# A change to a kernel

A Trainium2 kernel in Tile. Each change is traced through the code before it is run; then its result is given, and at the end why.

## The inputs

From the reference program:

~~~python
D_MODEL = 1024
BATCH = 1
SEQ = 512
DEPTH = 2
GRID_W = 64
CTX_LEN = 256
HEAD_DIM = 64
ATTN_W = D_MODEL // 2
N_Q_HEADS = ATTN_W // HEAD_DIM
N_KV_HEADS = max(1, N_Q_HEADS // 4)
GQA_GROUP = N_Q_HEADS // N_KV_HEADS
KV_W = N_KV_HEADS * HEAD_DIM
ROPE_AXIS_DIM = HEAD_DIM // 2
ROPE_THETA = 10000.0
Q_BLOCK = 128
FOURIER_W = D_MODEL // 4
FOURIER_GROUPS = 4
FOURIER_GROUP_DIM = FOURIER_W // FOURIER_GROUPS
HYENA_W = D_MODEL - ATTN_W - FOURIER_W
HYENA_BANDS = 16
HYENA_EMB = 1 + 2 * HYENA_BANDS
HYENA_FILTER_W = 64
HYENA_FAST_DECAY = 0.3
HYENA_SLOW_DECAY = 1.5
HYENA_TARGET = 1e-2
MIX_W = ATTN_W + FOURIER_W + HYENA_W
Q0 = 0
K0 = ATTN_W
V0 = K0 + KV_W
F0 = V0 + KV_W
H0 = F0 + FOURIER_W
IN_W = H0 + 3 * HYENA_W
D_FF = int(math.ceil(8 * D_MODEL / 3 / 128)) * 128
NORM_EPS = 1e-6
kernel_name = 'hybrid_attn_fourier_hyena_dit'
~~~

The reference program's inputs, by name, type and shape:

~~~text
x: float32 [1, 512, 1024]
c: float32 [1, 1024]
ctx: float32 [1, 256, 1024]
c_ctx: float32 [1024]
w_mod: float32 [2, 1024, 6144]
b_mod: float32 [2, 6144]
g_pre_mix: float32 [2, 1024]
g_post_mix: float32 [2, 1024]
g_pre_ffn: float32 [2, 1024]
g_post_ffn: float32 [2, 1024]
w_in: float32 [2, 1024, 1792]
g_q: float32 [2, 64]
g_k: float32 [2, 64]
w_fourier: float32 [2, 256, 256]
w_hy_conv: float32 [2, 3, 768]
b_hy_conv: float32 [2, 768]
hy_w1: float32 [2, 33, 64]
hy_b1: float32 [2, 64]
hy_fr1: float32 [2, 64]
hy_w2: float32 [2, 64, 64]
hy_b2: float32 [2, 64]
hy_fr2: float32 [2, 64]
hy_w3: float32 [2, 64, 512]
hy_bias: float32 [2, 256]
w_out: float32 [2, 1024, 1024]
w_up: float32 [2, 1024, 5632]
w_ffn_conv: float32 [2, 3, 5632]
b_ffn_conv: float32 [2, 5632]
w_down: float32 [2, 2816, 1024]
~~~

## The kernel

This version passes the check below. Parts that the changes do not touch are left out, as marked.

~~~python
import math
from contextlib import nullcontext
import concourse.bass as bass
import concourse.tile as tile
from concourse import mybir
from concourse.masks import make_identity
F32 = mybir.dt.float32
F32R = mybir.dt.float32r
I32 = mybir.dt.int32
AF = mybir.ActivationFunctionType
ALU = mybir.AluOpType
AX = mybir.AxisListType
PSUM = bass.MemoryType.PSUM
DRAM = bass.MemoryType.DRAM
P = 128
D = 1024
KD = 8
L = 512
C = 256
HD = 64
NH = 8
NKV = 2
DFF = 2816
MF = DFF // P
EPS = 1e-6
TWO_PI = 2.0 * math.pi
ROUND = 12582912.0
CW1 = 6.28125
CW2 = float(TWO_PI - CW1)
PI_LO = 3.1415925
V_BMOD, V_GPM, V_GPF, V_FCW, V_FCB, V_HCW, V_HCB, V_HB = 0, 48, 56, 64, 196, 240, 258, 264
V_N = 266
class Stream:
    def __init__(self, name, T, idx):
        self.name, self.T, self.NT, self.idx = name, T, T // P, idx
def f32(ap):
    return ap.bitcast(F32)
def tok(ap):
    return ap.rearrange("p (a t) -> p a t", t=256)
C512, C256, CTR, CF512 = 0.216, 0.109, 0.109, 0.86
BUFS = {"M": 27, "T": 5, "Q": 3, "L": 3, "Wr": 2, "Wh": 4, "Wl": 4, "Wm": 3}
RT = True
Z = {'go_mod00': 1.0, 'go_norm_c': 0.3, 'go_hyp_c': 0.5, 'go_kvf_c': 0.5, 'go_q_c': 0.5, 'go_out_c': 1.0, 'go_ffn_c': 0.1, 'go_ffn': [0.1, 0.1], 'SH0': [0.7, 0.7, 0.7, 0.4, 0.5], 'SH1': [0.7, 0.7, 0.7, 0.5, 0.5], 'w_norm_x': 0.0, 'w_attn_c': 0.0, 'w_four_c': 2.0, 'w_norm_cf': 12.0, 'w_gate00': 0.0, 'w_mod_f0': 0.0, 'w_mod10': 8.0, 'w_gate10': 0.0, 'w_mod_f1': 0.0, 'w_taps': 0.0, 'mlat1': 1.0, 'mlat0': 1.2, 'mlat2': 2.0, 'lat': 7.0, 'nt': 0.8, 'nt7': 0.8, 'mg': 2.0, 'hy0': 1.0, 'hy1': 7.0, 'hy2': 14.0, 'tp0': 9.0, 'tp1': 2.5, 'tp2': 1.5, 'tp3': 2.0, 'at0': 1.5, 'at1': 2.0, 'as': 3.5, 'lead': 1, 'wx1': 9.0, 'QK0': [3.0, 7.0, 3.0, 6.0], 'QK1': [5.0, 7.0, 3.0, 6.0], 'TC': [50.0, 10.0, 10.0], 'BG': [0.15, 0.3], 'WN': [9.0, 7.0], 'ND': [3, 4], 'GF': ['Wm', 2.0, 0.0], 'MD': [2, 2, 2, 2], 'DG': [15, 15, 0], 'RC': 3, 'TW': 0.5, 'KE': 4, 'MT': 3, 'PO': [['k', 'f', 'v'], ['f', 'k', 'v']], 'EF': 1, 'E0': 4, 'lane_k': 4, 'el_na': 2, 'el_nx1': 4, 'ec': 3, 'CT': ['T', 'Q', 'T'], 'FX': 1, 'OC': 'qhHkayf'}
NF = 2, 4
OR = "", "hcyqkf"
NC = None, 4
CE = True
CR = "LL"
class Net:
    def __init__(self, tc, I, out, pools):
        self.tc, self.nc, self.I, self.out = tc, tc.nc, I, out
        self.sb, self.psw, self.psn, self.dr = pools
        self.n = 0
        self.now = 0.0
        self.fillers = []
        self.diag, self.root = {}, {}
        self.kp = self.xl = None
        self.X = Stream("x", L, 0)
        self.Cx = Stream("c", C, 1)
    def phase(self, s, g=None):
        pass
    def add(self, name, gen, lane="mod", wait=0.0):
        self.fillers.append([gen, self.now + wait, name, lane])
    def step(self, f):
        self.phase(f[2], f[0])
        try:
            c, w = next(f[0])
        except StopIteration:
            self.fillers.remove(f)
            return
        self.now += c
        f[1] = self.now + w
    def ready(self, skip=None):
        lanes = {skip}
        for f in self.fillers:
            if f[3] not in lanes and f[1] <= self.now:
                return f
            lanes.add(f[3])
    def pump(self, g, skip=None):
        end = self.now + g
        while self.now < end:
            f = self.ready(skip)
            if f is None:
# ... lines 84 to 86 left out
                nxt = [v for k, v in heads.items() if k != skip]
                if not nxt or min(nxt) >= end:
                    self.now = end
                    return
# ... lines 91 to 93 left out
    def after(self, name, gen):
        while any(f[2] == name for f in self.fillers):
            yield 0.0, 1.0
        yield from gen
    def need(self, name):
        lane = [f[3] for f in self.fillers if f[2] == name]
        while any(f[2] == name for f in self.fillers):
            f = next(f for f in self.fillers if f[3] == lane[0])
            self.pump(f[1] - self.now, lane[0])
            self.step(f)
# ... lines 104 to 121 left out
    def nm(self, s):
        self.n += 1
        return f"{s}{self.n}"
    def tl(self, shape, dt, tag, s=None):
        return self.sb.tile(shape, dt, tag=tag, name=self.nm(s or tag), bufs=BUFS.get(tag, 1))
    def M(self, s, dt=F32R):
        return self.tl([P, 1024], dt, "M", s)
    def T(self, cols, s="t", dt=F32, parts=P, tag="T"):
        return self.tl([P, 512], dt, tag, s)[:parts, :cols]
    def Ld(self, cols, s, parts=P):
        return self.tl([P, 1024], F32, "L", s)[:parts, :cols]
    def small(self, s, cols, bufs=4, tag=None):
        return self.sb.tile([P, cols], F32, tag=tag or s, bufs=bufs, name=self.nm(s))
    def pw(self):
        return self.psw.tile([P, 1024], F32, tag="w", name=self.nm("pw"))
    def pn(self):
        return self.psn.tile([P, 512], F32, tag="n", name=self.nm("pn"))
    def split(self, hi, lo, src, el=None):
        nc = self.nc
        r = nc.scalar.copy(hi, src)
        (el or nc.vector).tensor_tensor(lo, src, f32(hi), op=ALU.subtract)
        return r
    def load_w(self, src, shape=None, el=None, tag=None, raw=None):
        shape = shape or [P, 1024]
        r = self.tl(shape, F32, raw or tag or "Wr")
        for i, a in enumerate(src if isinstance(src, list) else [src]):
            self.nc.sync.dma_start(r[:, 2 * i : 2 * i + 2] if isinstance(src, list) else r, a)
        h, lo = self.tl(shape, F32R, tag or "Wh"), self.tl(shape, F32R, tag or "Wl")
        self.split(h, lo, r, el)
        return h, lo
    def mm3(self, ps, l, r, first, last, **kw):
        nc = self.nc
        nc.tensor.matmul(ps, l[0], r[0], start=first, stop=False, **kw)
        nc.tensor.matmul(ps, l[0], r[1], start=False, stop=False, **kw)
        nc.tensor.matmul(ps, l[1], r[0], start=False, stop=last, **kw)
    def rsqrt(self, v, n, v2=0.0):
        nc = self.nc
        c = v.shape[1]
        b = 2 if c == 1 else 1
        x, h, y, t = (self.small(f"rs_{e}", c, 2 * b if e == "y" else b, tag=f"rs_{e}{c}") for e in "xhyt")
        nc.vector.tensor_scalar(x, v, v2, n * EPS, op0=ALU.add, op1=ALU.add)
        magic = 0x5F3759DF + ((n.bit_length() // 2) << 23)
        nc.vector.tensor_scalar(y.bitcast(I32), x.bitcast(I32), -0.5, float(magic), op0=ALU.mult, op1=ALU.add)
        nc.vector.tensor_scalar(h, x, -0.5 / n, None, op0=ALU.mult)
        for _ in range(3):
            if c == 1:
                nc.vector.scalar_tensor_tensor(t, y, y, h, op0=ALU.mult, op1=ALU.mult)
            else:
                nc.vector.tensor_tensor(t, y, y, op=ALU.mult)
                nc.vector.tensor_tensor(t, t, h, op=ALU.mult)
            nc.vector.scalar_tensor_tensor(y, t, 1.5, y, op0=ALU.add, op1=ALU.mult)
        return y
    def rstd(self, ss):
        nc = self.nc
        x, h, y, t = (self.small(f"rd_{e}", 1, 8 if e == "y" else 4) for e in "xhyt")
        nc.vector.tensor_scalar(x, ss[:, 0:1], ss[:, 1:2], EPS, op0=ALU.add, op1=ALU.add)
        nc.scalar.activation(y, x, AF.Sqrt)
        nc.vector.tensor_scalar(h, x, -0.5, None, op0=ALU.mult)
        nc.vector.reciprocal(y, y)
        nc.vector.scalar_tensor_tensor(t, y, y, h, op0=ALU.mult, op1=ALU.mult)
        nc.vector.scalar_tensor_tensor(y, t, 1.5, y, op0=ALU.add, op1=ALU.mult)
        return y
    def sumsq_half(self, s, src, h):
        self.nc.scalar.activation(self.T(512, "junk"), src, AF.Square, scale=1.0 / 32.0, accum_out=s[:, h : h + 1])
    def row_rstd(self, src):
        s = self.small("ss", 2, 6)
        for h in range(2):
            self.sumsq_half(s, src[:, h * 512 : (h + 1) * 512], h)
        return self.rsqrt(s[:, 0:1], 1, s[:, 1:2])
    def rows_rstd(self, xs):
        n = len(xs)
        s = self.small("ssn", 2 * n, 1).rearrange("p (h t) -> p h t", h=2)
        for t, x in enumerate(xs):
            for h in range(2):
                self.nc.scalar.activation(self.T(512, "junk"), x[:, h * 512 : (h + 1) * 512], AF.Square, accum_out=s[:, h, t : t + 1])
        self.nc.vector.tensor_tensor(s[:, 0], s[:, 0], s[:, 1], op=ALU.add)
        return self.rsqrt(s[:, 0], D)
    def const(self, n, shape):
        return self.sb.tile(shape, F32, tag=n, bufs=1, name=n)
    def conds(self):
        nc, t = self.nc, self.const
        cv = t("cv", [P, KD, 2])
        nc.sync.dma_start(cv, self.I["cvec"])
        self.cpad = t("cpad", [P, KD, 32])
        nc.vector.memset(self.cpad, 0.0)
        nc.scalar.activation(self.cpad[:, :, 0:2], cv, AF.Silu)
    def consts(self):
        nc, I, t = self.nc, self.I, self.const
        self.ident = t("ident", [P, P])
        make_identity(nc, self.ident)
        self.vec = []
        for l in range(2):
            v = t(f"vec{l}", [P, V_N])
            nc.sync.dma_start(v, I["vec"][l])
            self.vec.append(v)
        self.ones = t("ones", [P, 1])
        nc.vector.memset(self.ones, 1.0)
    def more_consts(self):
        nc, I, t = self.nc, self.I, self.const
        self.sel = t("sel", [P, 2])
        nc.sync.dma_start(self.sel, I["sel"])
    def mod_load(self, l, b, q, tag="Wm"):
        w = self.tl([P, 4, 256], F32, tag, "wm")
        with self.tc.issue_after(self.xl) if self.xl else nullcontext():
            self.nc.sync.dma_start(w, self.I["w_mod"][l, b, q])
        return w
    def mod_block(self, l, b, out, ahead=None, tag="Wm"):
        nc = self.nc
        ps = self.pn()
        for q in range(4):
            w = ahead[b, q] if ahead else self.mod_load(l, b, q, tag)
            cs = slice(q // 2 * 256, q // 2 * 256 + 256)
            for g in range(4):
                nc.tensor.matmul(ps[32 * g : 32 * g + 32, cs], self.cpad[:, q % 2 * 4 + g, :], w[:, g, :], start=q % 2 == 0, stop=q % 2 == 1, skip_group_check=True)
            if q < 3:
                yield 0.44, self.mlat
        s = self.small("mods", 512, 1)
        self.mods = nc.scalar.copy(s, ps).ins
        out.append(s)
        yield 0.44, Z["mg"]
    def mod_chan(self, l, which, out, ahead=None):
        nc = self.nc
        vec = self.vec[l]
        A = self.small("modA", 16, 3).rearrange("p (k s) -> p k s", s=2)
        B = self.small("modB", 16, 3).rearrange("p (k s) -> p k s", s=2)
        for dst, off in ((B, 0), (A, 1)):
            blk = which * 6 + off * 2
            for h in range(2):
                o = []
                yield from self.mod_block(l, blk + h, o, ahead)
                pt = self.pn()
                for c in range(4):
                    nc.tensor.transpose(pt[:, c * P : (c + 1) * P], o[0][:, c * P : (c + 1) * P], self.ident)
                view = pt.rearrange("p (c g r) -> p c r g", c=4, g=4)[:, :, 0:2, :]
                nc.vector.tensor_reduce(dst[:, 4 * h : 4 * h + 4, :], view, axis=AX.X, op=ALU.add)
                yield 0.44, 0.0
            bias = vec[:, V_BMOD + which * 24 + off * 8 : V_BMOD + which * 24 + off * 8 + 8]
            nc.vector.tensor_tensor(dst, dst, bias.unsqueeze(2).broadcast_to([P, 8, 2]), op=ALU.add)
        g = vec[:, (V_GPF if which else V_GPM) :][:, 0:8].unsqueeze(2).broadcast_to([P, 8, 2])
        nc.vector.scalar_tensor_tensor(A, A, 1.0, g, op0=ALU.add, op1=ALU.mult)
        out[l, which] = (A, B)
    def mod_gate(self, l, which, streams, tag="Wm"):
        nc, I = self.nc, self.I
        G = [self.M("G", F32) for _ in streams]
        for h in range(2):
            o = []
            yield from self.mod_block(l, which * 6 + 4 + h, o, None, tag)
            bb = self.Ld(1024, "bb").rearrange("p (e d) -> p e d", e=2)
            nc.gpsimd.dma_start(bb, I["rows"][l, which, h].partition_broadcast(P))
            for st, g in zip(streams, G):
                ps = self.pn()
                nc.tensor.matmul(ps, self.sel[:, st.idx : st.idx + 1].broadcast_to([P, P]), o[0], start=True, stop=True)
                gh = g[:, h * 512 : (h + 1) * 512]
                nc.vector.tensor_tensor(gh, ps, bb[:, 0], op=ALU.add)
# ... lines 276 to 279 left out
    def norm_diag(self, x, n):
        s = self.small("ss", 2, 6)
        for h in range(2):
            self.sumsq_half(s, x[:, h * 512 : (h + 1) * 512], h)
        dg = self.small("dg", P, 2)
        self.nc.vector.tensor_scalar(dg, self.ident, self.rstd(s), None, op0=ALU.mult)
        self.diag[id(n)] = x, dg
        return n
    def turn(self, ps, n, b):
        nc = self.nc
        x, dg = self.diag.get(id(n), (n, None))
        for k in range(4):
            src = x[:, (4 * b + k) * P : (4 * b + k + 1) * P]
            if dg is None:
                nc.tensor.transpose(ps[:, k * P : (k + 1) * P], src, self.ident)
            else:
                nc.tensor.matmul(ps[:, k * P : (k + 1) * P], src, dg, start=True, stop=True)
        if b:
            self.diag.pop(id(n), None)
    def norm_pre(self, x, n, dve=False, root=False):
        if root:
            s = self.small("ss", 2, 6)
            for h in range(2):
                self.sumsq_half(s, x[:, h * 512 : (h + 1) * 512], h)
# ... lines 304 to 309 left out
        else:
            self.nc.scalar.activation(n, x, AF.Copy, scale=r)
        return n
    def norm_tile(self, st, t, n, AB, el=None, dve=4):
        nc = self.nc
        el = el or nc.gpsimd
        A, B = AB
# ... lines 317 to 321 left out
        if id(n) in self.root:
            dg = self.small("dg", P, 2)
            nc.vector.tensor_scalar(dg, self.ident, self.root.pop(id(n)), None, op0=ALU.mult)
            self.diag[id(n)] = n, dg
        a, ts = t // 2, slice(t % 2 * P, t % 2 * P + P)
        for b in range(2):
            ps = self.pn()
            self.turn(ps, n, b)
            tf = self.T(512, "tf")
            for k in range(4):
                c = slice(k * P, (k + 1) * P)
                a_, b_ = A[:, 4 * b + k, st.idx : st.idx + 1], B[:, 4 * b + k, st.idx : st.idx + 1]
                if k < dve:
                    nc.vector.tensor_scalar(tf[:, c], ps[:, c], a_, b_, op0=ALU.mult, op1=ALU.add)
                else:
                    nc.scalar.activation(tf[:, c], ps[:, c], AF.Identity, scale=a_, bias=b_)
            for i in range(4 // kp):
                j = 4 * b // kp + i
                self.hi = self.split(hi[j][:, a, :, ts], lo[j][:, a, :, ts], tf[:, i * kp * P : (i + 1) * kp * P].rearrange("p (k t) -> p k t", t=P), el).ins
            yield 4 * CTR, Z["nt"]
    def norm_tile7(self, st, t, n, AB):
        nc = self.nc
        A, B = AB
        if t == 0:
            st.S, st.raw = {}, {}
        def put(name, src, el):
            if name not in st.S:
                st.S[name] = tuple(self.M("h").rearrange("p (k t) -> p k t", t=256) for _ in range(2))
            hi, lo = st.S[name]
            ts = slice(t % 2 * P, t % 2 * P + P)
            self.hi = self.split(hi[:, :, ts], lo[:, :, ts], src.rearrange("p (k t) -> p k t", t=P), el).ins
        dst = [n[:, 0:512], n[:, 512:1024]]
        st.raw[t] = dst
        for b in range(2):
            ps = self.pn()
            self.turn(ps, n, b)
            for k in range(4):
                c = slice(k * P, (k + 1) * P)
                a_, b_ = A[:, 4 * b + k, st.idx : st.idx + 1], B[:, 4 * b + k, st.idx : st.idx + 1]
                if k < Z["MD"][t]:
                    self.mod = nc.vector.tensor_scalar(dst[b][:, c], ps[:, c], a_, b_, op0=ALU.mult, op1=ALU.add).ins
                else:
                    nc.scalar.activation(dst[b][:, c], ps[:, c], AF.Identity, scale=a_, bias=b_)
            if t < 2:
                put(("11", "12")[b], dst[b], (nc.gpsimd, nc.vector)[t])
            yield 4 * CTR, Z["nt7"]
        if t < 2:
            return
# ... lines 370 to 380 left out
    def keep_h(self, st):
        for e in range(2):
            for i, t in enumerate(st.hh[e]):
                self.nc.sync.dma_start(self.dr["h"][e, i], f32(t.rearrange("p a k t -> p (a k t)")))
    def fetch_h(self, st):
        st.hh = [[self.M("h") for _ in range(2)] for _ in range(2)]
        for e in range(2):
            for i, t in enumerate(st.hh[e]):
                self.nc.gpsimd.dma_start(t, self.dr["h"][e, i])
        st.h = [tuple(st.hh[e][k // 4].rearrange("p (a k t) -> p a k t", a=1, k=4)[:, :, k % 4, :] for e in range(2)) for k in range(KD)]
    def norm_all(self, st, xt, AB, pre=False):
        if not pre:
            if st is self.X:
                r = self.rows_rstd(xt)
                self.root = {id(x): r[:, t : t + 1] for t, x in enumerate(xt)}
            else:
                for x in xt:
                    self.norm_pre(x, x)
            yield 0.0, self.lat
        for t in range(st.NT):
            yield from self.norm_tile(st, t, xt[t], AB, self.nc.vector if pre else None, Z["el_na"])
# ... lines 402 to 421 left out
    def nat(self, st, a, t):
        return a[:, t // 2, t % 2 * P : t % 2 * P + P]
    def par(self, st, a, t):
        half = st.NT // 2
        par, i = t // half, t % half
        return a[:, i, par:256:2]
    def load_gains(self, l):
        nc, I = self.nc, self.I
        gq = self.tl([P, 4, HD], F32, "gq")
        nc.sync.dma_start(gq, I["gqk"][l].partition_broadcast(P))
        nc.gpsimd.tensor_scalar(gq[:, 0:2], gq[:, 0:2], HD**-0.5, None, op0=ALU.mult)
        self.gq = gq
    def rope_tables(self):
        nc, I = self.nc, self.I
        self.tabs = []
        rc2 = self.tl([P, 2, 2, 4, HD], F32, "L", "rc")
        with self.behind_c():
            nc.gpsimd.dma_start(rc2, I["rope"])
        for e in range(2):
            rc = rc2[:, e]
            tab = self.sb.tile([P, 2, 4, HD], F32, tag="rtab", bufs=2, name=self.nm("rtab"))
            for s in range(2):
                nc.gpsimd.tensor_tensor(tab[:, s], rc[:, s], self.gq[:, 2 * e + s, :].unsqueeze(1).broadcast_to([P, 4, HD]), op=ALU.mult)
            self.tabs.append(tab)
# ... lines 446 to 464 left out
    def head_sumsq(self, dst, ps, n):
        nc = self.nc
        sq = self.T(n, "sq")
        nc.scalar.activation(sq, ps, AF.Square)
        nc.vector.tensor_reduce(dst, sq.rearrange("p (h d) -> p h d", d=HD), axis=AX.X, op=ALU.add)
    def proj_q(self, l, st, late=None, w=None):
        nc = self.nc
        yield from self.proj_acc(st, "w_in_t", l, 0, self.nat, late=late, w=w)
        qraw = [self.M("qraw", F32).rearrange("p (t h d) -> p t h d", t=2, d=HD) for _ in range(st.NT // 2)]
        qss = self.small("qss", st.NT * NH, 1, tag=f"qss{st.name}")
        for t in range(st.NT):
            nc.scalar.copy(qraw[t // 2][:, t % 2], self.acc[t].rearrange("p (h d) -> p h d", d=HD))
            self.head_sumsq(qss[:, t * NH : (t + 1) * NH], self.acc[t], 512)
        self.add("q" + st.name, self.post_q(st, qraw, qss), "qk")
# ... lines 479 to 482 left out
        st.Q = [self.M("Q").rearrange("p (h t) -> p h t", t=st.T) for _ in range(NH // hp)]
# ... lines 484 to 501 left out
    def alloc_kv(self):
        self.KD_ = [self.M("KDup")[:, :768] for _ in range(NKV)]
        self.KL_ = [self.M("KLo")[:, :768] for _ in range(NKV)]
        for h in range(NKV):
            self.nc.gpsimd.memset(f32(self.KL_[h][64 - 64 * h : 128 - 64 * h]), 0.0)
        self.V_ = [self.M("V")[:, :768].rearrange("p (t c) -> p t c", c=P) for _ in range(NKV)]
# ... lines 508 to 515 left out
        def put_k(t):
            ps = self.acc[t]
            nc.scalar.copy(kraw[:, t], ps[:, 0:P].rearrange("p (h d) -> p h d", d=HD))
            self.head_sumsq(kss[:, t * NKV : (t + 1) * NKV], ps[:, 0:P], P)
        def put_v(t):
            for h in range(NKV):
                v = self.V_[h][:, kt0 + t]
                self.split(v[:, 0:HD], v[:, HD:P], self.acc[t][:, P + h * HD : P + (h + 1) * HD])
        def put_f(t):
            if full:
                fv = st.f[t // 2][:, t % 2]
                self.split(fv[:, 0, :], fv[:, 1, :], self.acc[t][:, 256:512])
# ... lines 528 to 532 left out
    def post_k(self, st, kraw, kss, kt0):
# ... lines 534 to 536 left out
        for t in range(st.NT):
            o = self.head_norm_rope(kraw[:, t], NKV, rstd[:, t * NKV : (t + 1) * NKV], 1, t, st is self.X)
            ks = self.sb.tile([P, NKV, 2, HD], F32R, tag="ks", bufs=2, name=self.nm("ks"))
# ... lines 540 to 551 left out
    def conv3(self, dst, ps, w0, w1, w2, b):
        nc = self.nc
        T = dst.shape[1]
        nc.scalar.activation(dst, ps, AF.Identity, scale=w1, bias=b)
        nc.vector.scalar_tensor_tensor(dst[:, 1:T], ps[:, 0 : T - 1], w0, dst[:, 1:T], op0=ALU.mult, op1=ALU.add)
        nc.vector.scalar_tensor_tensor(dst[:, 0 : T - 1], ps[:, 1:T], w2, dst[:, 0 : T - 1], op0=ALU.mult, op1=ALU.add)
# ... lines 558 to 565 left out
        def conv(m, ps):
            cw = [vec[:, V_HCW + 6 * j + m : V_HCW + 6 * j + m + 1] for j in range(3)]
            dst = self.T(st.T, "v") if m >= 4 else (st.x0 + st.u)[m]
            self.conv3(dst, ps, *cw, vec[:, V_HCB + m : V_HCB + m + 1])
            if m >= 4:
                nc.gpsimd.tensor_tensor(st.u[m - 4], st.u[m - 4], dst, op=ALU.mult)
        def weights(m, el=None):
            return self.load_w(self.I["w_in_c"][l, m], [P, KD, P], el)
# ... lines 574 to 610 left out
    def sine(self, a, ps, b, fr):
        nc = self.nc
        T = a.shape[1]
        n = self.T(T, "sn", parts=64)
        nc.vector.tensor_scalar(a, ps, b, fr, op0=ALU.add, op1=ALU.mult)
        nc.vector.tensor_scalar(n, a, 1.0 / TWO_PI, ROUND, op0=ALU.mult, op1=ALU.add)
        nc.vector.tensor_scalar(n, n, -ROUND, None, op0=ALU.add)
        for c in (CW1, CW2):
            nc.vector.scalar_tensor_tensor(a, n, -c, a, op0=ALU.mult, op1=ALU.add)
        nc.vector.tensor_scalar(a, a, PI_LO, -PI_LO, op0=ALU.min, op1=ALU.max)
        nc.scalar.activation(a, a, AF.Sin)
        return a
    def dft(self, key, st, a, ft):
        shape = [P, 2, 2, st.NT // 2, P] if key == "hdft" else [P, 2, 2, st.T // 2]
        t = self.tl(shape, F32R, "L", "dft")
        self.nc.gpsimd.dma_start(t, self.I[f"{key}_{st.name}"][a, ft])
        return [(t[:, w, 0], t[:, w, 1]) for w in range(2)]
    def half2(self, s):
        return self.T(512, s).rearrange("p (s d) -> p s d", s=2)
    def behind_c(self):
        return self.tc.issue_after(self.kp) if self.kp else nullcontext()
    def filter_taps(self, l, st, o):
        nc, I = self.nc, self.I
        half = st.NT // 2
        hw = self.sb.tile([64, 644], F32, tag="hw", bufs=1, name=self.nm("hw"))
# ... lines 636 to 640 left out
        src, w = zT, w1
# ... lines 642 to 675 left out
        ps = self.pn()
# ... lines 677 to 708 left out
    def dft_fwd(self, st, mats, src):
        half = st.NT // 2
        ps = self.pn()
        for par in range(2):
            mat = mats[par]
            for r in range(half):
                self.mm3(ps[:, par * 256 : (par + 1) * 256], (mat[0][:, r, :], mat[1][:, r, :]), src(par * half + r), r == 0, r == half - 1)
        return ps
    def hyena(self, l, st, keep):
# ... lines 718 to 736 left out
        for ft in range(nf):
# ... lines 738 to 743 left out
            U = v4(self.M("U", F32))
# ... lines 745 to 766 left out
        Y = []
        for ft in range(nf):
# ... lines 769 to 775 left out
            F = U
# ... lines 777 to 857 left out
    def scores(self, st, h, t):
        nc = self.nc
        NK = 768 if st is self.X else 256
        kv = h // (NH // NKV)
        hp = 1024 // st.T
        Q = st.Q[h // hp][:, h % hp]
        segs = [(0, 512), (512, 768)] if NK == 768 else [(0, 256)]
        ps = self.pw()
# ... lines 866 to 879 left out
    def attention(self, st):
        nc = self.nc
        NKT = 6 if st is self.X else 2
        T, NT = st.T, st.NT
        st.p, st.den = {}, {}
        todo = [(h, t) for h in range(NH) for t in range(NT)]
        lead = NT + Z["lead"]
        def ahead(n):
            c = 0.0
            for _ in range(n):
                if todo:
                    c += self.scores(st, *todo.pop(0))
            return c
        yield ahead(2), Z["at0"]
        yield ahead(lead - 2), Z["at1"]
        LAG = 2
# ... lines 896 to 928 left out
    def attention_small(self, st):
        nc = self.nc
        T, NT = st.T, st.NT
# ... lines 932 to 934 left out
        for i in range(NH + 2):
            c = 0.0
            if i < NH:
                kv = i // g
                Q = st.Q[i // hp][:, i % hp]
# ... lines 940 to 954 left out
            if 0 <= i - 1 < NH:
                p = ps_.pop(i - 1)
                pt = self.pn()
                for kt in range(NT):
                    for t in range(NT):
                        nc.tensor.transpose(pt[:, (kt * NT + t) * P : (kt * NT + t + 1) * P], p[:, t, kt * P : (kt + 1) * P], self.ident)
                pT = self.M("pT").rearrange("p (e k) -> p e k", e=2)
                self.split(pT[:, 0], pT[:, 1], pt)
                pTs[i - 1] = pT
                c += 4 * CTR
            if i >= 2:
# ... lines 966 to 969 left out
                for kt in range(NT):
                    for e in range(2):
                        nc.tensor.matmul(acc, self.V_[h // g][:, kt], pT[:, e, kt * T : (kt + 1) * T], start=kt == 0 and e == 0, stop=kt == NT - 1 and e == 1)
                for t in range(NT):
                    nc.tensor.matmul(rb[:, t * P : (t + 1) * P], den[:, t : t + 1].broadcast_to([P, P]), self.ident, start=True, stop=True)
                self.head_out(st, h, acc, rb)
                c += 4 * C256 + NT * 0.22
            yield c, Z["as"]
    def head_out(self, st, h, acc, rb):
        nc = self.nc
        b0 = 64 * (h % 2)
        me, ot = slice(b0, b0 + 64), slice(64 - b0, 128 - b0)
        tf, of = self.T(st.T, "tf"), self.T(st.T, "of")
        nc.scalar.copy(tf[me], acc[ot])
        nc.vector.tensor_tensor(of[me], acc[me], tf[me], op=ALU.add)
        nc.vector.tensor_tensor(self.mixf(st, h // 2)[me], of[me], rb[me], op=ALU.mult)
    def mixf(self, st, k):
        n = 1024 // st.T
        if k // n not in st.mix:
            st.mix[k // n] = self.M("mix", F32).rearrange("p (k t) -> p k t", k=n)
        return st.mix[k // n][:, k % n, :]
    def load_r(self, src):
        x = self.M("xr", F32)
        self.nc.sync.dma_start(x, src)
        return x
    def residual(self, st, t, x, ss):
        nc = self.nc
        y = st.y[t]
        r = self.rstd(ss)
        for h in range(2):
            hs = slice(h * 512, (h + 1) * 512)
            nc.vector.scalar_tensor_tensor(y[:, hs], y[:, hs], r, x[:, hs], op0=ALU.mult, op1=ALU.add)
    def mix_out(self, l, st, src, dst, nxt=None):
        nc = self.nc
        T, NT = st.T, st.NT
# ... lines 1005 to 1014 left out
        st.y = [self.M("y", F32) for _ in range(NT)]
        ss = [self.small("ss", 2, 6) for _ in range(NT)]
        G = st.G[0]
        def half(t, ps, h):
            hs = slice(h * 512, (h + 1) * 512)
            self.sumsq_half(ss[t], ps, h)
            nc.vector.tensor_tensor(st.y[t][:, hs], ps, G[:, hs], op=ALU.mult)
        xr = [self.load_r(src[t]) for t in range(NT)]
# ... lines 1023 to 1029 left out
        for t in range(NT):
            ps = self.pn() if t < 2 else self.pw()[:, :512]
            for k in range(KD):
                self.mm3(ps, tuple(self.nat(st, a, t) for a in mx[k]), w[k], k == 0, k == KD - 1)
                if fine and k % 2 and k < KD - 1:
                    yield 6 * C512, 0.0
            half(t, ps, 1)
            self.residual(st, t, xr[t], ss[t])
            nc.sync.dma_start(dst[t], st.y[t])
            if nxt:
                nxt(t, xr[t])
            yield (6 if fine else 24) * C512, 0.0
    def ffn_conv(self, l, m, e, dst, src):
        vec = self.vec[l]
        c = e * MF + m
        cw = [vec[:, V_FCW + 44 * j + c : V_FCW + 44 * j + c + 1] for j in range(3)]
        self.conv3(dst, src, *cw, vec[:, V_FCB + c : V_FCB + c + 1])
    def ffn_down(self, l, st, g, ms, begin, el=None, early=0, mid=None):
        nc = self.nc
        end = ms[-1] == MF - 1
        if begin and st is self.X:
            st.y = [self.M("y", F32) for _ in range(st.NT)]
        wd = {k: self.load_w(self.I["w_down"][l, k], el=nc.gpsimd if el else None) for k in ms}
        if end:
            ss = [self.small("ss", 2, 6) for _ in range(st.NT)]
            xr = [self.load_r(self.src[st.name][t]) for t in range(st.NT)]
        acc = {}
        def add(t, h, ks):
            hs, ts = slice(h * 512, (h + 1) * 512), slice(t * P, (t + 1) * P)
            if (t, h) not in acc:
                if h == 0:
                    acc[t] = self.pw()
                acc[t, h] = acc[t][:, hs]
            for k in ks:
                self.mm3(acc[t, h], (g[k][:, 0, ts], g[k][:, 1, ts]), (wd[k][0][:, hs], wd[k][1][:, hs]), k == ms[0], k == ms[-1])
            yield 3 * len(ks) * C512, 0.0
        for t in range(early):
            for h in range(2):
                yield from add(t, h, ms[:-1])
        for t in range(st.NT):
            y = st.y[t]
            for h in range(2):
                hs = slice(h * 512, (h + 1) * 512)
                yield from add(t, h, ms[-1:] if t < early else ms)
                if end:
                    nc.vector.tensor_tensor(y[:, hs], y[:, hs], acc[t, h], op=ALU.add)
                    self.sumsq_half(ss[t], y[:, hs], h)
                    nc.gpsimd.tensor_tensor(y[:, hs], y[:, hs], st.G[1][:, hs], op=ALU.mult)
            if begin:
                nc.scalar.copy(y, acc[t])
            elif not end:
                nc.vector.tensor_tensor(y, y, acc[t], op=ALU.add)
            else:
                self.tail(st, t, xr[t], ss[t])
                if t == Z["MT"] and mid:
                    yield from mid
    def ffn_c(self, l):
        nc, st = self.nc, self.Cx
        G = 2
        st.y = [self.M("y", F32) for _ in range(st.NT)]
        g = {}
        def up(m):
            o = self.T(512, "ft")
            for e in range(2):
                w = self.load_w(self.I["w_up"][l, m, e], [P, KD, P], raw=CR[e])
                ps = self.pn()[:, :256]
                for k in range(KD):
                    self.mm3(tok(ps), (w[0][:, k, :], w[1][:, k, :]), st.h[k], k == 0, k == KD - 1)
                self.ffn_conv(l, m, e, o[:, e * 256 : (e + 1) * 256], ps)
                yield 24 * C256, 0.0
            if m % 2 == 0:
                gt = self.M("gc").rearrange("p (m e t) -> p m e t", m=2, e=2)
                g[m], g[m + 1] = gt[:, 0], gt[:, 1]
            a = o[:, 0:256]
            nc.scalar.activation(a, a, AF.Silu)
            nc.gpsimd.tensor_tensor(a, a, o[:, 256:512], op=ALU.mult)
            self.split(g[m][:, 0], g[m][:, 1], a)
        groups = [list(range(a, a + G)) for a in range(0, MF, G)]
        for i, ms in enumerate(groups):
            for j, m in enumerate(ms):
                yield from up(m)
                if i and j == 0:
                    yield from self.ffn_down(l, st, g, groups[i - 1], i == 1, CE)
        self.need("gate_f")
        self.rest_c = self.ffn_down(l, st, g, groups[-1], False, CE)
    def ffn_x(self, l):
        nc, st = self.nc, self.X
        G = 2
        g, S = {}, st.S
        EF = nc.gpsimd if Z["EF"] else nc.vector
        w, u = {}, {}
        te = nc.gpsimd
        V_, P_ = nc.vector, nc.gpsimd
        E0, E1 = ([V_, P_][Z["E0"] // 8 % 2], [V_, P_][Z["E0"] // 4 % 2]), ([V_, P_][Z["E0"] // 2 % 2], [V_, P_][Z["E0"] % 2])
        PIN = 1
        def half(a, i):
            return a[:, i * 512 : (i + 1) * 512]
        def quad(a, i):
            return a[:, i * 512 : (i + 1) * 512].rearrange("p (k c) -> p k c", c=P)
        def prep_first(m):
            r = self.tl([P, 1024], F32, "Wm", "r")
            nc.sync.dma_start(r, self.I["w_up"][l, m, 0].rearrange("p k c -> p (k c)"))
            h = self.M("wf"), self.M("wf")
            self.split(*h, r, EF)
            w[m] = {"11": tuple(quad(a, 0) for a in h), "21": tuple(quad(a, 1) for a in h)}
        def prep(m):
            r = [self.tl([P, 1024], F32, "Wr" if m == 0 else "Wm", "r") for _ in range(2)]
            for e in range(2):
                nc.sync.dma_start(r[e], self.I["w_up"][l, m, e].rearrange("p k c -> p (k c)"))
            q = lambda x, i: tuple(quad(a, i) for a in x)
            if m not in w:
                h = self.tl([P, 1024], F32R, "Wh"), self.tl([P, 1024], F32R, "Wl")
                self.split(*h, r[0], E0[m] if m < 2 else None)
                w[m] = {"11": q(h, 0), "21": q(h, 1)}
            t13, t24 = (self.tl([P, 1024], F32, "L", "tt") for _ in range(2))
# ... lines 1145 to 1148 left out
            def later():
                h = [(self.tl([P, 1024], F32R, "Wh"), self.tl([P, 1024], F32R, "Wl")) for _ in range(2)]
                f = self.M("w22")
                with self.tc.issue_after(self.hi) if 0 < m < 3 else self.tc.issue_after(self.mod) if PIN and m == 0 else nullcontext():
                    el = E1[m] if m < 2 else None
                    self.split(*h[1], t24, el)
                    self.split(*h[0], t13, el)
                    self.split(half(f, 0), half(f, 1), half(r[1], 1), el)
                w[m].update({"T1": q(h[0], 0), "T3": q(h[0], 1), "T2": q(h[1], 0), "T4": q(h[1], 1), "22": (quad(f, 0), quad(f, 1))})
            u["w", m] = later
        def first(m):
            C = self.T(512, "C", tag=Z["CT"][m > 0])
            a = u.pop(("a", m)) if ("a", m) in u else self.pn()
            a, c = a[:, :256], self.pn()[:, :256]
            yield from prod(m, a, "11", "11")
            nc.scalar.copy(C[:, 0:256], a)
            yield from prod(m, c, "12", "21")
            nc.vector.tensor_tensor(C[:, 0:256], C[:, 0:256], c, op=ALU.add)
            u[m] = a, C
        def prod(m, ps, left, right, start=True):
            for k in range(4):
                wh, wl = w[m][right]
                sh, sl = S[left]
                self.mm3(ps, (wh[:, k], wl[:, k]), (sh[:, k], sl[:, k]), start and k == 0, k == 3, skip_group_check=True)
            yield 12 * C256, 0.0
        def rest(m):
            a, C0 = u.pop(m)
            C1 = self.T(512, "C", tag=Z["CT"][2])
            C = C0, C1
            b = self.pn()[:, :256]
# ... lines 1179 to 1202 left out
        for i, ms in enumerate(groups):
            for j, m in enumerate(ms):
                if m == 0:
# ... lines 1206 to 1211 left out
                    if l:
                        self.need("norm_xf3")
                    for n in range(2):
                        u.pop(("w", n))()
                    if l == 0 and Z["RC"] == -1:
                        yield from self.rest_c
                    yield from rest(0)
                    if l == 0 and Z["RC"] == 0:
                        yield from self.rest_c
                    continue
                if m >= NF[l]:
                    yield from first(m)
                if l == 0 and Z["RC"] == m + 0.5:
                    yield from self.rest_c
                yield from rest(m)
                if l == 0 and Z["RC"] == m:
                    yield from self.rest_c
                if i and j == 0:
                    yield from self.ffn_down(l, st, g, groups[i - 1], i == 1)
        self.need("gate_f")
        if l == 0:
            self.need("mod10")
            self.mlat = Z["mlat2"]
            self.add("gate10", self.mod_gate(1, 0, [st]), "mod", Z["w_gate10"])
            self.add("mod_f", self.mod_chan(1, 1, self.AB), "mod", Z["w_mod_f1"])
            self.load_gains(1)
            self.alloc_kv()
            self.need("tail_c1")
            self.fetch_h(self.Cx)
        for c, w_ in self.ffn_down(l, st, g, groups[-1], False, None, 2, self.proj_kvf(1, self.Cx, False, Z["KE"]) if l == 0 else None):
            yield c, Z["TW"] if l == 0 else 0.0
    def load_x(self, src, st):
        r = []
        for t in range(st.NT):
            x = self.M("x", F32)
            i = self.nc.sync.dma_start(x, src[t]).ins
            r.append(x)
        if st is self.X:
            self.xl = i
        return r
    def run(self):
        nc, I = self.nc, self.I
        X, Cx = self.X, self.Cx
        self.lat = Z["lat"]
        self.mlat = Z["mlat0"]
        self.conds()
        self.src = src = {"x": I["x"], "c": I["ctx"]}
        self.AB = AB = {}
        keep = self.dr["keep"]
        X.G, Cx.G = {}, {}
        ahead = {(0, q): self.mod_load(0, 0, q, "M") for q in range(4)}
        xc = self.load_x(src["c"], Cx)
        self.consts()
        ahead.update({(b, q): self.mod_load(0, b, q, "M") for b in (1, 2, 3) for q in range(4)})
        self.more_consts()
        self.load_gains(0)
        taps = {}
        def filters(n, l, st, after=""):
            taps[n] = {}
            self.add("taps_" + n, self.after(after, self.filter_taps(l, st, taps[n])), "taps", Z["w_taps"])
            self.add("filter_" + n, self.after("taps_" + n, self.filter_spectrum(l, st, keep[n], taps[n])), "spec")
# ... lines 1273 to 1276 left out
        self.mlat = Z["mlat1"]
        for l in range(2):
# ... lines 1279 to 1290 left out
                def start_x():
                    self.need("norm_x")
                    if not done:
                        self.rope_tables()
                    if Z["FX"] == 1 and not done:
                        filters("x0", 0, X)
                        filters("x1", 1, X)
# ... lines 1298 to 1367 left out
            def nxt_f(t, xr, l=l, last=last):
                n = self.norm_diag(X.y[t], xr) if Z["DG"][l] >> t & 1 else self.norm_pre(X.y[t], xr, t >= Z["ND"][l], RT)
                gen = self.norm_tile7(X, t, n, AB[l, 1])
                self.add(f"norm_xf{t}", gen, "norm", Z["WN"][l])
# ... lines 1372 to 1378 left out
            if last:
                self.need("norm_xf1")
            def tail_c(t, xr, ss):
                self.residual(Cx, t, xr, ss)
                yield 0.0, Z["TC"][1]
                n = self.norm_diag(Cx.y[t], xr)
                yield 0.0, Z["TC"][2]
                yield from self.norm_tile(Cx, t, n, AB[1, 0], *NC)
                if t == 1:
                    self.keep_h(Cx)
            def tail(st, t, xr, ss):
                if st is Cx:
                    self.add(f"tail_c{t}", tail_c(t, xr, ss), "normc", Z["TC"][0])
                    return
                self.residual(st, t, xr, ss)
                if last:
                    nc.sync.dma_start(self.out[t], st.y[t])
                else:
                    nc.sync.dma_start(self.dr["x2"][t], st.y[t])
                    n = self.norm_diag(st.y[t], xr) if Z["DG"][2] >> t & 1 else self.norm_pre(st.y[t], xr, False, RT)
                    self.add(f"norm_x1_{t}", self.norm_tile(st, t, n, AB[1, 0], None, Z["el_nx1"]), "normx", Z["wx1"])
# ... lines 1400 to 1407 left out
def hybrid(tc, I, out):
    with (
        tc.tile_pool(name="sb", bufs=1) as sb,
        tc.tile_pool(name="psw", bufs=2, space=PSUM) as psw,
        tc.tile_pool(name="psn", bufs=4, space=PSUM) as psn,
        tc.tile_pool(name="dr", bufs=1, space=DRAM) as drp,
    ):
        d = lambda n, shape: drp.tile(shape, F32, name=n)
        dr = {n: d("spill_" + n, [T // P, P, D]) for n, T in (("c", C), ("x0", L), ("x1", L), ("x2", L))}
        dr["h"] = d("spill_h", [2, 2, P, D])
        dr["keep"] = {n: {"K": d("k_" + n, [T // 256, P, 2, 2, 256]), "mid": d("m_" + n, [1, 2, 256])} for n, T in (("c", C), ("x0", L), ("x1", L))}
        Net(tc, I, out, (sb, psw, psn, dr)).run()
def _hilo(a):
    import numpy as np
    a = np.asarray(a, np.float64)
    f = a.astype(np.float32)
    hi = ((f.view(np.uint32) + np.uint32(0x800)) & np.uint32(0xFFFFF000)).view(np.float32)
    lo = (a - hi.astype(np.float64)).astype(np.float32)
    lo = ((lo.view(np.uint32) + np.uint32(0x800)) & np.uint32(0xFFFFF000)).view(np.float32)
    return hi, lo
def _shape_constants():
    import numpy as np
    c = {}
    for name, T in (("x", L), ("c", C)):
        H = T // 2
        R = H // P
# ... lines 1434 to 1441 left out
        def tiles(m):
            h, l = _hilo(m)
            return np.stack([a.reshape(R, P, -1).transpose(1, 0, 2) for a in (h, l)], 1)
# ... lines 1445 to 1469 left out
    col = np.tile(np.arange(64, dtype=f), L // 64)
# ... lines 1471 to 1522 left out
def kernel(**inputs):
    import concourse.bacc as _bacc
    from concourse.bass_utils import run_bass_kernel_spmd as _run
    nc = _bacc.Bacc("TRN2", target_bir_lowering=False, num_devices=1)
    arrays = {**_layout(inputs), **_shape_constants()}
    I = {n: nc.dram_tensor(n, v.shape, mybir.dt.from_np(v.dtype), kind="ExternalInput").ap() for n, v in arrays.items()}
    out = nc.dram_tensor("out_0", (L // P, P, D), F32, kind="ExternalOutput").ap()
    with tile.TileContext(nc, schedule_with_timeline_sim=True) as tc:
        hybrid(tc, I, out)
    r = _run(nc, [arrays], core_ids=[0])
    return r.results[0]["out_0"].reshape(1, L, D)
~~~

## The check

Each version is built for the chip and then run in the instruction-level simulator with its race detector on. The run must end, and the outputs must be finite and agree with the reference within bounds. A version can fail by a data race, a semaphore race, a deadlock, NaN or inf, wrong values, a read of memory that it has not written, or a refusal by the build. The simulator fills memory that was never written with NaN and refuses most reads of bytes that still belong to an earlier tile. Tile gives a tile its slot at its first write; tiles of one tag take their slots in the order in which the code first writes them, while other ready work may be reordered; a deadlock over slots is found when the kernel is built. The race detector takes semaphore waits and drains, with what follows from them, as order. Queue order serves between TensorE's matmuls and transposes, except in the row-tile case below; on another engine it does not order a compute instruction's write after an earlier compute instruction's read, whatever the distance. It also counts as data races, when nothing orders them, two engines on one PSUM bank and 32-partition quadrant, reads included; two matmuls from different row tiles of one tiling mode into one bank and quadrant; and two Pool instructions in which different Q7 cores both read or both write the same 16 partitions, the cores being counted from each operand's start partition. A wait on an engine's compute instruction covers its earlier compute instructions. Most reads of SBUF or PSUM bytes last written under another tensor's name are refused, padding included.

## Change 1, to the kernel above

~~~diff
--- before.py
+++ after.py
@@ -228,17 +228,18 @@
     def mod_block(self, l, b, out, ahead=None, tag="Wm"):
         nc = self.nc
         ps = self.pn()
-        for q in range(4):
-            w = ahead[b, q] if ahead else self.mod_load(l, b, q, tag)
-            cs = slice(q // 2 * 256, q // 2 * 256 + 256)
-            for g in range(4):
-                nc.tensor.matmul(ps[32 * g : 32 * g + 32, cs], self.cpad[:, q % 2 * 4 + g, :], w[:, g, :], start=q % 2 == 0, stop=q % 2 == 1, skip_group_check=True)
-            if q < 3:
-                yield 0.44, self.mlat
+        for h in range(2):
+            w = [ahead[b, 2 * h + i] if ahead else self.mod_load(l, b, 2 * h + i, tag) for i in range(2)]
+            cs = slice(h * 256, h * 256 + 256)
+            for i in (range(2) if ahead else (1, 0)):
+                for g in range(4):
+                    nc.tensor.matmul(ps[32 * g : 32 * g + 32, cs], self.cpad[:, i * 4 + g, :], w[i][:, g, :], start=bool(ahead) == (i == 0), stop=bool(ahead) == (i == 1), skip_group_check=True)
+            if h == 0:
+                yield 0.88, 2 * self.mlat
         s = self.small("mods", 512, 1)
         self.mods = nc.scalar.copy(s, ps).ins
         out.append(s)
-        yield 0.44, Z["mg"]
+        yield 0.88, Z["mg"]
     def mod_chan(self, l, which, out, ahead=None):
         nc = self.nc
         vec = self.vec[l]
@@ -1110,6 +1111,8 @@
                 yield from up(m)
                 if i and j == 0:
                     yield from self.ffn_down(l, st, g, groups[i - 1], i == 1, CE)
+            if i % 2 and i < 8:
+                self.need(f"norm_xf{i // 2}")
         self.need("gate_f")
         self.rest_c = self.ffn_down(l, st, g, groups[-1], False, CE)
     def ffn_x(self, l):
~~~

### Trace

**Step 1. The diff.**
- Hunk 1, loop: `for q in range(4)` becomes `for h in range(2)`, with a list `w` of two weight tiles per half. Tiles are [P, 4, 256] F32, tag "Wm" (3 slots), or "M" when `ahead` holds them.
- Hunk 1, order: `i` runs 0, 1 with `ahead` and 1, 0 without. The start and stop expressions follow. It touches one "n" PSUM bank per block, four 32-partition column tiles, columns 0–255 and 256–511.
- Hunk 1, yields: 0.88 with wait `2 * self.mlat`, and 0.88 with `Z["mg"]`.
- Hunk 2: `ffn_c` calls `self.need(f"norm_xf{i // 2}")` for i = 1, 3, 5, 7. This touches the emission order of `norm_tile7`, hence the tags "M" and "n".

**Step 2. Indices.** Old q = 0, 1, 2, 3 gave cpad rows 0–3, 4–7, 0–3, 4–7 and columns 0–255 twice, then 256–511 twice. New q = 2h + i gives (0,0), (0,1), (1,0), (1,1), with cpad index `i * 4 + g` and `cs` from `h * 256`. The keys `ahead[b, 2 * h + i]` run over q 0..3, all filled by `run` for b = 0..3. The pairing of cpad row with weight tile is unchanged, and every key exists.

**Step 3. Are the flags right when the order is reversed?**
- With `ahead`: `bool(ahead)` is True, so i = 0 starts and i = 1 stops; i = 0 is issued first.
- Without: i = 1 gives start = (False == False) = True and stop = (False == True) = False. Then i = 0 gives start = (False == True) = False and stop = True. Since i = 1 is issued first, its start precedes the accumulation.

The first matmul in each half overwrites and the second adds. Only the fp32 order of one addition changes.

**Step 4. Does a start in half 1 destroy half 0?** On trn2 a start clears the written-bits of the whole 2 KiB bank on the written quadrants, not the data, as the Trainium skill's PSUM page states. For g = 0 the sequence on quadrant 0 is: start on columns 0–255, add on columns 0–255, then start on columns 256–511, add there. When the second start clears the bits, half 0 has received both its matmuls and is not added to again. For g = 1, 2, 3 the quadrant is a different one, so their starts leave quadrant 0 alone. Each group is closed before the next start in its quadrant.

**Step 5. Do the four g matmuls race?** They have K = 128, so they use all rows and are distinct column tiles of 32. No two row tiles are involved. The later reader, `nc.scalar.copy(s, ps)`, reads bytes written by all matmuls of both halves: 4 quadrants × 2 × 256 columns = 512 columns on 128 partitions. Tile derives its wait from those writes. Nothing in the bank is read unwritten.

**Step 6. Can two live weight tiles block themselves?** Without `ahead`, w[0] is loaded, then w[1]; the first matmul reads w[1], and w[0] is released only after the second set. Two slots are therefore required together, where one sufficed before. The printed tag default is "Wm" and `BUFS` gives it 3. `Z['GF'][0]` is also "Wm". For h = 0 slots 0 and 1 are taken; for h = 1, slot 2 and then slot 1, which is free once half 0's i = 1 matmuls are done. Those matmuls do not depend on half 1. A block alone makes progress.

**Step 7. Can other "Wm" tiles take the missing slot?** `prep(m)` for m > 0 loads two "Wm" tiles, and `later` still reads `r[1]`. `prep_first` loads one and splits it at once into "M". If only `r[1]` is outstanding, 1 + 2 = 3 slots fit exactly. If `r[0]` is outstanding too, for instance because "t13" and "t24" wait for "L" slots (3, two per m), w[1] waits for a `prep` tile to go. That is a deadlock if that release needs an "n" bank first written after the block's `ps`, since the block's first write of `ps` now needs w[1]. The candidate chain is `later` for m = 0, held by `issue_after(self.mod)`, behind a `norm_tile7` that follows the block in code. The call sites of `prep`, those of `mod_gate` other than the `gate10` one, and lines 1145–1148 are left out, so the printed lines neither build nor exclude this chain.

**Step 8. Does hunk 2 bear on that chain?** In layer 0 the needs put all four `norm_xf` tiles before the end of group 7 of 11 in `ffn_c`. If they were queued by then, a gate block emitted after that has no such norm behind it. In layer 1 no `ffn_c` call is visible; there the printed guards are `self.need("norm_xf1")` and `self.need("norm_xf3")`. The risk of step 7 narrows to layer 1 and to blocks pumped between the `prep` and `later` calls.

**Step 9. Can `need` itself fail?** If no filler has the name, the `while any(...)` is false and the call returns. If one exists, the lane "norm" is stepped in order: i = 1 finishes `norm_xf0`, i = 3 `norm_xf1`, i = 5 `norm_xf2`, i = 7 `norm_xf3`; i = 9 calls nothing. `norm_tile7` at t = 0 creates `st.S` and later t extend it, and lane order keeps that. `ffn_c` already calls `self.need("gate_f")`, so a need from inside this generator is not a new form of call.

**Step 10. Does hunk 2 move "M" tiles dangerously?** Each filler waits `Z["WN"][0]` = 9 and then takes two yields in its printed part, (4 × 0.109, 0.8). A group of `ffn_c` has four yields of 24 × 0.109 = 2.6, so groups 0 and 1 alone cover about 21 units, plus a down part. The pump would normally have emitted `norm_xf0` by i = 1, and the other three well before i = 7. The calls are then mostly empty and "M" order barely moves. The full total of 27 slots cannot be formed, since part of `norm_tile7` is left out.

**Step 11. Yields.** Old cost per block was 4 × 0.44 = 1.76; new is 2 × 0.88 = 1.76. Waits were 3 × mlat + mg, now 2 × mlat + mg. The generator is only a pacing device; data order is set by Tile. Emission positions shift slightly, which feeds only the slot question of step 7.

**Step 12. Weighing.** Values, flags, bank clearing, coverage and names close on printed lines. The riskiest new access is the load of w[1] while w[0] is held; `"Wm": 3` in `BUFS` closes it for a block by itself and beside one retained `r[1]`. A slot cycle with `prep` remains possible but is not established by printed lines. The forecast is a pass, with a build-time deadlock as the main alternative.

Verdict before the run: it passes the check (chance of passing: 60 in 100).

### Result

The version deadlocked.

~~~text
DeadlockException: Deadlock detected!
Tile tt2715_14152 (needed by I-14155, InstTensorTensor from kernel.py::1150) is waiting for a slot of tag 'L' of pool 'sb' (bufs=3); all of that tag's slots are held by tt2705_14100, tt2706_14101, tt2714_14151.
Tile Wr2805_14674 (needed by I-14675, InstDMACopy from kernel.py::148) is waiting for a slot of tag 'Wr' of pool 'sb' (bufs=2); all of that tag's slots are held by Wr2802_14668, r2702_14093.
Tile wm2744_14300 (needed by I-14301, InstDMACopy from kernel.py::226) is waiting for a slot of tag 'Wm' of pool 'sb' (bufs=3); all of that tag's slots are held by r2710_14143, r2711_14144, wm2743_14298.
If the tiles on a line above must be live at the same time, raise bufs= for their tag or give some of them another tag.
  line 1533, in kernel: with tile.TileContext(nc, schedule_with_timeline_sim=True) as tc:
~~~

## Trying a fix

Step 7 found this cycle: wm2743 (`w[0]`) waits beside r2710 and r2711 for wm2744 before `ps` is written; tt2715 needs an "L" slot from tt2705, tt2706 or tt2714, likely behind `later` for m = 0. Loading inside the `i` loop restores one live "Wm" tile per block.

~~~diff
--- before.py
+++ after.py
@@ -230,9 +230,9 @@
         ps = self.pn()
         for h in range(2):
-            w = [ahead[b, 2 * h + i] if ahead else self.mod_load(l, b, 2 * h + i, tag) for i in range(2)]
             cs = slice(h * 256, h * 256 + 256)
             for i in (range(2) if ahead else (1, 0)):
+                w = ahead[b, 2 * h + i] if ahead else self.mod_load(l, b, 2 * h + i, tag)
                 for g in range(4):
-                    nc.tensor.matmul(ps[32 * g : 32 * g + 32, cs], self.cpad[:, i * 4 + g, :], w[i][:, g, :], start=bool(ahead) == (i == 0), stop=bool(ahead) == (i == 1), skip_group_check=True)
+                    nc.tensor.matmul(ps[32 * g : 32 * g + 32, cs], self.cpad[:, i * 4 + g, :], w[:, g, :], start=bool(ahead) == (i == 0), stop=bool(ahead) == (i == 1), skip_group_check=True)
             if h == 0:
                 yield 0.88, 2 * self.mlat
~~~

With both r tiles of `prep(1)` held, the third "Wm" slot now suffices: the i = 1 tile is loaded, its four matmuls write `ps` and free the slot, and the i = 0 tile follows. Weight pairing, start flags and the reversed order stay. The paired yields and the `need` calls still move emission points, so a second slot cycle that this one hid remains the main risk; a pass is the likelier outcome. Chance of passing: 80 in 100.

The patched version passed the check.

The pass confirms that this cycle is gone; no chip run was made. The patch cures it, giving up loading both tiles of a half before its first matmul, in every block without `ahead`; paired yields and reversed order stay. "or tt2714" is false as a release: its `later` also needs tt2715. "before `ps` is written" presumes half 0, which the message does not say. The `need` hunk is unproven alone.

## Why change 1 failed

By the check's text, Tile gives a slot at first write and first writes of one tag keep code order, so a tile that waits can hold up a later tile whose consumer would free the slot. The old loop used each weight tile before loading the next, so one free "Wm" slot was enough.

On a chip. The build stops while the instructions are being ordered, so no program exists and nothing reaches a chip.

The trace in hindsight. Step 7 wrote down a chain that fits the message but left it as one that "the printed lines neither build nor exclude". It set "If only `r[1]` is outstanding, 1 + 2 = 3 slots fit exactly" beside it as an equal case and did not follow its own "3, two per m", although `for n in range(2): u.pop(("w", n))()` shows that both preps come before the first `later()`. Two preps need four "L" tiles, so `prep(1)` cannot finish before the `later()` of m = 0 runs.

Step 8 narrowed the risk to layer 1 and to blocks pumped between the `prep` and `later` calls. The second half fits the run; the message does not name the layer. Step 8 listed `self.need("norm_xf3")` as a guard, yet in layer 1 it stands between the preps and the `later()` calls. `need` pumps other lanes, so a modulation block can be emitted there ahead of the norm to which `self.mod` pins `later()`. The printed lines of `ffn_x` and `need` allow this. This link is inferred: the message shows no "n" bank, and the calls of `prep` and the one that queues `gate_f` are left out.

Step 12's closing by `"Wm": 3` counted one retained raw tile; the message shows two. Steps 3 to 5, on flags and banks, stand by the code, and the patched version passes with the same flags.

To carry over. When a loop that consumed each staged tile before loading the next now holds two at once, count the slots other users of that tag still hold at that point, following what frees them through every other tag and `issue_after` edge. A fit within the block alone does not close the question.
